# A change to a kernel

A Trainium2 kernel in raw Bass. Each change is traced through the code before it is run; then its result is given, and at the end why.

## The inputs

From the reference program:

~~~python
D_MODEL = 1024
BATCH = 1
SEQ = 256
DEPTH = 2
HEAD_DIM = 64
ROPE_DIM = HEAD_DIM // 4
ROPE_THETA = 500000.0
NORM_EPS = 1e-6
NEG = -1e30
BAND_BLOCK = 128
MAX_POS_OFFSET = 4096
NSA_HEADS = D_MODEL // HEAD_DIM
NSA_KV_HEADS = 4
NSA_GROUP = NSA_HEADS // NSA_KV_HEADS
CMP_BLOCK = 32
CMP_STRIDE = 16
CMP_HIDDEN = 4 * HEAD_DIM
SEL_BLOCK = 64
SEL_TOPN = 8
FORCE_SCORE = 1e4
WIN = 512
NSA_Q_CHUNK = 64
NSA_IN = NSA_HEADS * HEAD_DIM + 6 * NSA_KV_HEADS * HEAD_DIM + 3 * NSA_HEADS
DIL_PATTERNS = ((128, 1), (512, 4), (2048, 16))
N_DIL = len(DIL_PATTERNS)
DIL_HEADS = D_MODEL // HEAD_DIM
DIL_IN = N_DIL * 3 * DIL_HEADS * HEAD_DIM
D_FF = ((8 * D_MODEL + 3 * 256 - 1) // (3 * 256)) * 256
N_NSA_LAYERS = (DEPTH + 1) // 2
N_DIL_LAYERS = DEPTH // 2
kernel_name = 'hybrid_nsa_dilated_swiglu_trunk'
_drawn_inputs = setup_inputs
def setup_inputs(seed: int = 0) -> dict:
    key = jax.random.key(seed)
    ks = jax.random.split(key, 20)
    f32 = jnp.float32
    def nrm(k, shape, fan_in):
        return jax.random.normal(k, shape, f32) * (fan_in ** -0.5)
    def gain(k, shape):
        return 1.0 + 0.02 * jax.random.normal(k, shape, f32)
    nA, nB = N_NSA_LAYERS, N_DIL_LAYERS
    x = jax.random.normal(ks[0], (BATCH, SEQ, D_MODEL), f32)
    positions = (jax.random.randint(ks[1], (BATCH, 1), 0, MAX_POS_OFFSET, jnp.int32)
                 + jnp.arange(SEQ, dtype=jnp.int32)[None, :])
    return {
        'x': x,
        'positions': positions,
        'norm_mix_pre': gain(ks[2], (DEPTH, D_MODEL)),
        'norm_mix_post': gain(ks[3], (DEPTH, D_MODEL)),
        'norm_ffn_pre': gain(ks[4], (DEPTH, D_MODEL)),
        'norm_ffn_post': gain(ks[5], (DEPTH, D_MODEL)),
        'ffn_w_gu': nrm(ks[6], (DEPTH, D_MODEL, 2 * D_FF), D_MODEL),
        'ffn_w_down': nrm(ks[7], (DEPTH, D_FF, D_MODEL), D_FF),
        'nsa_w_in': nrm(ks[8], (nA, D_MODEL, NSA_IN), D_MODEL),
        'nsa_cmp_pos': 0.1 * jax.random.normal(ks[9], (nA, CMP_BLOCK, HEAD_DIM), f32),
        'nsa_cmp_wk1': nrm(ks[10], (nA, CMP_BLOCK * HEAD_DIM, CMP_HIDDEN), CMP_BLOCK * HEAD_DIM),
        'nsa_cmp_wk2': nrm(ks[11], (nA, CMP_HIDDEN, HEAD_DIM), CMP_HIDDEN),
        'nsa_cmp_wv1': nrm(ks[12], (nA, CMP_BLOCK * HEAD_DIM, CMP_HIDDEN), CMP_BLOCK * HEAD_DIM),
        'nsa_cmp_wv2': nrm(ks[13], (nA, CMP_HIDDEN, HEAD_DIM), CMP_HIDDEN),
        'nsa_w_o': nrm(ks[14], (nA, NSA_HEADS * HEAD_DIM, D_MODEL), NSA_HEADS * HEAD_DIM),
        'dil_w_in': nrm(ks[15], (nB, D_MODEL, DIL_IN), D_MODEL),
        'dil_w_o': nrm(ks[16], (nB, DIL_HEADS * HEAD_DIM, D_MODEL), DIL_HEADS * HEAD_DIM),
    }
def setup_inputs(seed=0):
    import zlib
    import numpy as np
    out = dict(_drawn_inputs(seed))
    spreads = {}
    factors = {'norm_ffn_post': 3.511}
    for name, (base, spread) in spreads.items():
        noise = np.random.default_rng([zlib.crc32(name.encode()), seed]).standard_normal(out[name].shape)
        drawn = base * np.exp(spread * noise) if base else spread * noise
        out[name] = __import__('jax').numpy.asarray(drawn.astype(out[name].dtype))
    for name, factor in factors.items():
        out[name] = (out[name] * factor).astype(out[name].dtype)
    return out
~~~

## The kernel

This version passes the check below. Parts that the changes do not touch are left out, as marked.

~~~python
from contextlib import ExitStack
import numpy as np
import concourse.bass as bass
from concourse import mybir
ALU = mybir.AluOpType
ACT = mybir.ActivationFunctionType
AX = mybir.AxisListType.X
F32 = mybir.dt.float32
F32R = mybir.dt.float32r
BF16 = mybir.dt.bfloat16
I32 = mybir.dt.int32
P = 128
D = 1024
S = 256
MT = S // P
KT = D // P
DH = 64
H = D // DH
HK = 4
G = H // HK
FF = 2816
FJ = FF // 256
EPS = 1e-6
NEG = -1e30
SCALE = DH ** -0.5
ROT = DH // 4
THETA = 500000.0
CMP, STRIDE = 32, 16
NC = (S - CMP) // STRIDE + 1
PIECE = 2048
XT_PITCH = S + 16
RING = 7
PAIRS_NSA = MT * H // 2
AHEAD = 3
TWO_PI = 6.283185307179586
MAGIC = 12582912.0
INF = 3.0e38
RS_MAGIC, RS_A, RS_K = float(0x5F210000), 1.207094421068867, 1.3861413103946667
N_CMPKV, N_SEL, N_WIN, N_Q0, N_W1, N_Q1, N_NSAO = 0, 2, 4, 6, 8, 10, 12
N_FFN0 = 16
FFN_PIECES = 3 * FJ
N_DIL = N_FFN0 + FFN_PIECES
N_DILO = N_DIL + 36
N_FFN1 = N_DILO + 4
N_END = N_FFN1 + FFN_PIECES
DIL_G = 4
DIL_N = 384
QK, V01, V2 = "qk", "v01", "v2"
def dil_chunks(g):
    qk = [(QK, p) for p in range(3)]
    if g == 0:
        return qk + [(V01, 0), (V2, 0)]
    return [(V01, 0)] + [(V2, 0)] * (g == 2) + qk
class Tile:
    def __init__(self, e, g, chunk, kind, pat, m, qk_no):
        self.e, self.g, self.chunk, self.kind, self.pat, self.m, self.qk_no = e, g, chunk, kind, pat, m, qk_no
def dil_tiles():
    tiles, chunk, qk_no = [], 0, 0
    for g in range(DIL_G):
        kinds = dil_chunks(g)
        order = [(i, m) for i in range(len(kinds)) for m in range(MT)]
        if g == 0:
            order[1], order[2] = order[2], order[1]
        for i, m in order:
            kind, pat = kinds[i]
            tiles.append(Tile(len(tiles), g, chunk + i, kind, pat, m, qk_no if kind == QK else None))
            qk_no += kind == QK
        chunk += len(kinds)
    return tiles
TILES = dil_tiles()
LAST_E = len(TILES)
N_TURNS = sum(x.kind == QK for x in TILES)
def pair_start(g, t):
    slots = [2 * x.e for x in TILES if x.g == g + 1]
# ... lines 75 to 80 stand in the diff
    def __add__(self, k):
        return Piece(self.n0 + k)
    @property
    def slot(self):
        return self.n0 % RING
    def loaded(self):
        return 16 * (self.n0 // RING + 1)
    @property
    def woven(self):
        if N_DIL <= self.n0 < N_DILO:
            return True
        for first in (N_FFN0, N_FFN1):
            k = self.n0 - first
            if 0 <= k < FFN_PIECES - 1:
                return k < 2 or (k - 2) % 3 < 2
        return False
    @property
    def split_no(self):
        return self.n0 - 2 if self.n0 >= N_Q1 else self.n0
    def halves(self, k):
        return 2 * self.split_no + k
def view(t, off, dims, p0=0, n=P):
    width = int(np.prod(t.shape[1:]))
    return bass.AP(t, p0 * width + off, [[width, n]] + [list(d) for d in dims])
def build(nc, x, positions, norm_mix_pre, norm_mix_post, norm_ffn_pre, norm_ffn_post, ffn_w_gu,
          ffn_w_down, nsa_w_in, nsa_cmp_pos, nsa_cmp_wk1, nsa_cmp_wk2, nsa_cmp_wv1, nsa_cmp_wv2,
          nsa_w_o, dil_w_in, dil_w_o, out):
    ctx = ExitStack()
    with ctx:
        place = [(int(nc.sbuf_base) + 31) // 32 * 32]
        def sb(name, shape, dt=F32, at=None):
            size = int(np.prod(shape[1:])) * mybir.dt.size(dt)
            if at is None:
                at = place[0]
                place[0] = (at + size + 31) // 32 * 32
            assert at + size <= nc.sbuf_usable_end, name
            return nc.alloc_sbuf_tensor_at(name, shape, dt, offset=at)
        def zone(size):
            at = place[0]
            place[0] = at + size
            return at
        at_hi = place[0]
        w_hi = sb("w_hi", [P, RING, PIECE], F32R)
        w1_k = sb("w1_k", [P, RING, PIECE], at=at_hi)
        at_lo = zone(RING * PIECE * 4)
        w_lo = sb("w_lo", [P, RING, PIECE], F32R, at=at_lo)
        w_raw = sb("w_raw", [P, RING, PIECE], at=at_lo)
        h = sb("h", [P, MT, D])
        at_tmp = zone(MT * D * 4)
        tmp = sb("tmp", [P, MT, D], at=at_tmp)
        probs = sb("probs", [P, 4, 512], at=at_tmp)
        pair = sb("pair", [P, 2, HK, S], at=at_tmp)
        xt_hi = sb("xt_hi", [P, KT, XT_PITCH], F32R)
        xt_lo = sb("xt_lo", [P, KT, XT_PITCH], F32R)
        at_gp = zone(D * 4)
        g_post = sb("g_post", [P, D], at=at_gp)
        w2k = sb("w2k", [P, 2, 2, DH], at=at_gp)
        w2v = sb("w2v", [P, 2, DH], at=at_gp + 1024)
        hid_k = sb("hid_k", [P, 2, 64], at=at_gp + 1536)
        e_hid = sb("e_hid", [P, 256], at=at_gp + 2048)
        gates_t = sb("gates_t", [48, S], at=at_gp + 2048)
        hid_r = sb("hid_r", [P, 256], at=at_gp + 3072)
        rows = [sb("rows_mix", [16, P], at=at_gp + 3072), sb("rows_rest", [32, P], at=at_gp + 3584)]
        at_a = zone(45056)
        q_t = sb("q_t", [P, H // 2, S], at=at_a)
        gw_hi = sb("gw_hi", [P, KT, P], F32R, at=at_a)
        gw_lo = sb("gw_lo", [P, KT, P], F32R, at=at_a + 4096)
        gw_raw = sb("gw_raw", [P, KT, P], at=at_a + 12288)
        qu_t = sb("qu_t", [P, H // 4, S], at=at_a + 8192)
        tb = sb("tb", [P, 16, 2, HK, 16], at=at_a + 12288)
        probs_b = sb("probs_b", [P, 4, 512], at=at_a + 12288)
        k_both = sb("k_both", [P, 2, HK, S], at=at_a + 20480)
        v_nsa = sb("v_nsa", [P, 2, MT, HK * DH], at=at_a + 28672)
        vc_bd = sb("vc_bd", [64, HK, G * DH], at=at_a + 32768)
        pc_t = sb("pc_t", [64, 2 * HK, P], at=at_a + 36864)
        junk_nsa = [sb("junk_nsa0", [P, D], at=at_a + 8192), sb("junk_nsa1", [P, D], at=at_a + 40960)]
        stage_nsa = sb("stage_nsa", [P, MT, 512], at=at_a + 40960)
        qk_t = sb("qk_t", [P, 4, 4, S], at=at_a)
        v0 = sb("v0", [P, 2, MT, 4 * DH], at=at_a + 16384)
        v12 = sb("v12", [P, 3, MT, 2, 4 * DH], at=at_a + 20480)
# ... lines 161 to 228 left out
        def pair_units(g, t):
            return 8 * g + 2 * t, 8 * g + 2 * t + 1
# ... lines 231 to 306 left out
        def _(sp):
# ... lines 308 to 373 left out
            for g in range(DIL_G):
# ... lines 375 to 462 left out
        def _(act):
# ... lines 464 to 727 left out
                    for s in range(2):
                        step(it * 2 + (2 + s), Piece(n0 + 8 + 6 * it + 3 * s))
                j, nx = FJ - 1, Piece(n0 + 3 * FJ - 1)
                split(nx)
                ht_out(j - 1, 1)
                split(nx + 1, (0,))
                silu_step(j, 0)
                split(nx + 1, (1,))
                ht_out(j, 0)
                split(nx + 2, (0,))
                post_squares(b + 1, 0)
                split(nx + 2, (1,))
                silu_step(j, 1)
                ht_out(j, 1)
                if layer == 0:
                    xt_out(2, 0, 0, 1)
                    xt_out(2, 0, 1, 1)
                    h_squares(2, 0)
                post_squares(b + 1, 1)
                split(n0 + FFN_PIECES + 2)
            attend(16)
            split(17, (1,))
            post_squares(1, 0, (0,))
            pt_out_nsa(turns_nsa(15))
            ot_hi_nsa(3, 0, 3)
            pt_out_nsa(turns_nsa(15) + 1)
            post_squares(1, 0, (1,))
            split(18, (0,))
            ot_hi_nsa(3, 3, 4)
            split(18, (1,))
            xt_out(1, 0, 0, 2)
            split(19, (0,))
            xt_out(1, 0, 1, 2)
            split(19, (1,))
            post_squares(1, 1)
            h_squares(1, 0)
            ffn(0, N_FFN0)
            def dil_evac(x):
                act.wait_ge(proj_done[1], x.e + 1)
                b = x.e % 2
                if x.kind == QK:
                    if x.e in (0, 2):
                        act.wait_ge(rs_ready[2], x.m + 1)
                    ins = act.activation(stage_dil[:, x.qk_no % 2, :], bank(b), ACT.Copy, scale=rs[:, x.m:x.m + 1])
                elif x.kind == V01:
                    if x.g == 0 and x.m == 0:
                        act.wait_ge(rs_perm_ready, 2)
                    ins = act.activation(v0[:, x.g % 2, x.m, :], bank(b, 0, 256), ACT.Copy,
                                         scale=rs_perm[:, x.m:x.m + 1])
                    if x.g % 2 == 0:
                        for cls in range(2):
                            ins = act.activation(v12[:, x.g % 3, x.m, cls, :], bank(b, 256, 256), ACT.Copy,
                                                 scale=rs_v[:, 0, cls, x.m:x.m + 1])
                else:
                    for cls in range(2):
                        ins = act.activation(v12[:, (x.g + 1) % 3, x.m, cls, :], bank(b, 256, 256), ACT.Copy,
                                             scale=rs_v[:, 1, cls, x.m:x.m + 1])
                ins.then_inc(proj_out[1], 1)
            def dil_turn_out(x):
                if x.kind != QK:
                    return
                act.wait_ge(turned[1], x.qk_no + 1)
                at = qk_slot(x.g, x.pat) * 4 * S
                src = (2 + x.qk_no % 2) * 512
                for hp in range(2):
                    act.activation(view(qk_t, at + hp * S + 32 * x.m, [[P, 2], [64, 2], [1, 32]]),
                                   view(ps, src + P * hp, [[1, 2], [2, 2], [4, 32]]), ACT.Copy, scale=-SCALE)
                at, src = at + 2 * S, src + 2 * P
                if x.pat == 2 and x.m == 0:
                    act.activation(view(qk_t, at + P - 1, [[S, 2], [P, 2], [1, 1]]),
                                   view(ps, src, [[P, 2], [1, 2], [2, 1]]), ACT.Copy)
                    ins = act.activation(view(qk_t, at, [[S, 2], [P, 2], [1, 63]]),
                                         view(ps, src + 2, [[P, 2], [1, 2], [2, 63]]), ACT.Copy)
                else:
                    ins = act.activation(view(qk_t, at + x.m * 64 - (x.pat == 2), [[S, 2], [P, 2], [1, 64]]),
                                         view(ps, src, [[P, 2], [1, 2], [2, 64]]), ACT.Copy)
                ins.then_inc(turn_out[1], 1)
            def dil_pt_out(w):
                act.wait_ge(pt_psum[1], w + 1)
                act.activation(p_t2[:, w % 2, 0:DIL_N], bank(PT_BANK, 0, DIL_N), ACT.Copy).then_inc(pt_out[1], 1)
            def dil_ot_hi(g, c=0, n=S):
# ... lines 809 to 822 stand in the diff
            n = N_DIL + AHEAD
            split(n)
            dil_evac(TILES[0])
            xt_out(2, 1, 0, 1)
            xt_out(2, 1, 1, 1)
            dil_turn_out(TILES[0])
            dil_evac(TILES[1])
            h_squares(2, 1)
            split(n + 1)
            split(n + 2)
            dil_turn_out(TILES[1])
            dil_evac(TILES[2])
            split(n + 3)
            dil_turn_out(TILES[2])
            for e in range(4, LAST_E):
                k = 2 * TILES[e].chunk + TILES[e].m
                dil_evac(TILES[e - 1])
                split(n + k, (0,))
                dil_attend(2 * e)
                dil_turn_out(TILES[e - 1])
                split(n + k, (1,))
                dil_attend(2 * e + 1)
            def exp_of(t, odd):
                exp_unit(pair_units(3, t)[odd])
            def pt_of(t, odd):
                dil_pt_out(pair_units(3, t)[odd])
            n = N_DILO
            dil_evac(TILES[-1])
            split(n + 3, (0,))
            dil_turn_out(TILES[-1])
            split(n + 3, (1,))
            exp_of(0, 0)
            exp_of(0, 1)
            split(n + 4, (0,))
            exp_of(1, 0)
            pt_of(0, 0)
            exp_of(1, 1)
            pt_of(0, 1)
            split(n + 4, (1,))
            exp_of(2, 0)
            pt_of(1, 0)
            exp_of(2, 1)
            pt_of(1, 1)
            dil_ot_hi(3, 0, P)
            exp_of(3, 0)
            pt_of(2, 0)
            exp_of(3, 1)
            pt_of(2, 1)
            split(n + 5, (0,))
            post_squares(3, 0)
            pt_of(3, 0)
            pt_of(3, 1)
            dil_ot_hi(3, P, P)
            split(n + 5, (1,))
            split(n + 6, (0,))
            xt_out(3, 0, 0, 3)
            split(n + 6, (1,))
            xt_out(3, 0, 1, 3)
            post_squares(3, 1)
            h_squares(3, 0)
            split(n + 7)
            ffn(1, N_FFN1)
        @block.vector
        def _(dve):
            done = [0]
            def link(ins):
                done[0] += 1
                ins.then_inc(dve_step, 1)
                dve.wait_ge(dve_step, done[0])
            def split(n, halves=(0, 1)):
                if isinstance(n, int):
                    n = Piece(n)
                if n.n0 >= N_END:
                    return
                for k in halves:
                    dve.wait_ge(hi_ready, n.halves(k + 1))
                    c = 1024 * k
                    dve.tensor_tensor(w_lo[:, n.slot, c:c + 1024], w_raw[:, n.slot, c:c + 1024],
                                      w_hi[:, n.slot, c:c + 1024].bitcast(F32), ALU.subtract)\
                       .then_inc(lo_ready, 1)
            def rsqrt(totals, dst):
                v, hv, hk, y, t, y15 = (nt[:, i:i + 1] for i in range(6))
                if len(totals) == 1:
                    link(dve.tensor_scalar(v, totals[0], D * EPS, None, ALU.add))
                else:
                    link(dve.scalar_tensor_tensor(v, totals[0], D * EPS, totals[1], ALU.add, ALU.add))
                dve.tensor_scalar(hv, v, -0.5, None, ALU.mult)
                link(dve.tensor_scalar(y.bitcast(I32), v.bitcast(I32), -0.5, RS_MAGIC, ALU.mult, ALU.add))
                link(dve.scalar_tensor_tensor(t, y, hv, y, ALU.mult, ALU.mult))
                dve.tensor_scalar(hk, hv, RS_K * RS_K, None, ALU.mult)
                link(dve.scalar_tensor_tensor(y, t, RS_A, y, ALU.add, ALU.mult))
                dve.tensor_scalar(y15, y, 1.5 * RS_K * float(D) ** 0.5, None, ALU.mult)
                link(dve.scalar_tensor_tensor(t, y, hk, y, ALU.mult, ALU.mult))
                link(dve.scalar_tensor_tensor(t, t, 5.0 / 3.0, t, ALU.add, ALU.mult))
                return dve.scalar_tensor_tensor(dst, t, 1.25, y15, ALU.add, ALU.mult)
            def h_rs(b, m):
                dve.wait_ge(sq_h[b], m + 1)
                rsqrt([ssq[:, m:m + 1]], rs[:, m:m + 1]).then_inc(rs_ready[b], 1)
                dve.wait_ge(rs_ready[b], m + 1)
            def xt_lo_out(b, m, half, gain):
                dve.wait_ge(xt_hi_ready[b], 2 * m + half + 1)
                for k in range(4):
# ... lines 925 to 1266 left out
            def dil_mask(g, t):
                for w in pair_units(g, t):
# ... lines 1269 to 1274 left out
            def dil_norm(g, t, odd):
                norm_unit(pair_units(g, t)[odd])
# ... lines 1277 to 1280 left out
            def dil_attend(s, late):
                if not late:
                    for g, t in pairs_at(s, 1):
                        dil_norm(g, t, 0)
                    for g, t in pairs_at(s, 0):
                        dil_mask(g, t)
                else:
                    for g, t in pairs_at(s, 1):
                        dil_norm(g, t, 1)
                    for g, t in pairs_at(s, 4):
# ... lines 1291 to 1362 left out
        def _(pe):
# ... lines 1364 to 1800 left out
                if layer == 0:
                    turn_h2(0, 0)
                    turn_h2(0, 1)
                down(j, 1, end, last=True)
                owed[0] = 1
            ffn(0, N_FFN0)
            def turn_rs():
                pe.wait_ge(rs_ready[2], 2)
                for m in range(MT):
                    for par in range(2):
                        ins = pe.matmul(ps[64 * m:64 * m + 64, 7, par:par + 1],
                                        view(ident, par, [[2, 64]]), rs[:, m:m + 1], start=True, stop=True)
                ins.then_inc(rs_turned, 1)
            def wrap_rs():
                pe.wait_ge(rs_perm_ready, 1)
                pe.matmul(bank(7, MT, MT), ident[:, 1:P + 1], rs_perm[:, :], start=True, stop=True)\
                  .then_inc(rs_wrapped, 1)
            def dil_gemm(x, mid, need=None):
                if x.e >= 2:
                    pe.wait_ge(proj_out[1], x.e - 1)
                if x.e >= 2 and mixes_until(x.e - 2):
                    pe.wait_ge(v_mixed, mixes_until(x.e - 2))
                if x.kind == V2:
                    pe.wait_ge(xt_padded, 1)
                gemm(x.e % 2, x.m, Piece(N_DIL + 2 * x.chunk), x.m == 0, x.m == 1, done=proj_done[1],
                     cols={QK: None, V01: slice(x.m, S, 2), V2: slice(x.m + 2, S + 2, 2)}[x.kind],
                     need=need, mid=mid)
            def dil_turn(x):
                if x.kind != QK:
                    return
                pe.wait_ge(roped[1], x.qk_no + 1)
                if x.qk_no >= 2:
                    pe.wait_ge(turn_out[1], x.qk_no - 1)
                for k in range(4):
                    ins = turn(2 + x.qk_no % 2, k, stage_dil[:, x.qk_no % 2, P * k:P * k + P])
                ins.then_inc(turned[1], 1)
            def head(g, pat, t, j, c, n, step=1):
                return view(qk_t, (qk_slot(g, pat) * 4 + 2 * t + j // 2) * S + c, [[step, n]],
                            p0=DH * (j % 2), n=DH)
            def dil_scores(g, t):
                (m, hp), ws = dil_unit(t), pair_units(g, t)
                if ws[0] >= 2:
                    pe.wait_ge(masked[1], ws[0])
                for odd, w in enumerate(ws):
                    j = 2 * hp + odd
                    mm(bank(score_bank(w), 0, S), head(g, 0, 0, j, m * P, P), head(g, 0, 1, j, 0, S), True, True)
                for pat in (1, 2):
                    for cls in range(2):
                        for odd, w in enumerate(ws):
                            j, c = 2 * hp + odd, cls if pat == 1 else 1 - cls
                            ins = mm(ps[64 * cls:64 * cls + 64, score_bank(w), 256 + c:DIL_N:2],
                                     head(g, pat, 0, j, m * P + 64 * cls, 64), head(g, pat, 1, j, m * P + c, 64, 2),
                                     True, True)
                            if pat == 2 and cls:
                                ins.then_inc(scores[1], 1)
            def dil_turn_probs(w):
                pe.wait_ge(normed[1], w + 1)
                if w >= 1:
                    pe.wait_ge(pt_out[1], w)
                for k in range(3):
                    ins = turn(PT_BANK, k, probs[:, w % 4, P * k:P * k + P])
                ins.then_inc(pt_psum[1], 1)
            def dil_pv(g, t):
                (m, hp), ws = dil_unit(t), pair_units(g, t)
                if t == 0 and g:
                    pe.wait_ge(ot_ready[1], g)
                pe.wait_ge(pt_out[1], ws[1] + 1)
                c = OT_BANK * 512 + hp * S + m * P
                for mk in range(MT):
                    for odd, w in enumerate(ws):
                        at = (2 * hp + odd) * DH
                        mm(view(ps, c, [[1, 2], [2, 64]], p0=DH * odd, n=DH), v0[:, g % 2, mk, at:at + DH],
                           p_t2[:, w % 2, P * mk:P * mk + P], mk == 0, False, skip_group_check=True)
                for cls in range(2):
                    for odd, w in enumerate(ws):
                        at = (2 * hp + odd) * DH
                        ins = mm(view(ps, c + cls, [[2, 64]], p0=DH * odd, n=DH), v12[:, g % 3, m, cls, at:at + DH],
                                 p_t2[:, w % 2, 256 + 64 * cls:320 + 64 * cls], False, True, skip_group_check=True)
                if t == 3 or (g, t) == (3, 1):
                    ins.then_inc(pv_done[1], 1)
# ... lines 1881 to 1894 stand in the diff
                def mid():
                    dil_attend(2 * e + 1)
                    if e > 4:
                        dil_turn(TILES[e - 1])
                return mid
            dil_gemm(TILES[0], None, need=need(0))
            turn_h2(1, 0)
            turn_h2(1, 1)
            dil_gemm(TILES[1], None)
            dil_turn(TILES[0])
            dil_gemm(TILES[2], None, need=need(1))
            dil_turn(TILES[1])
            dil_gemm(TILES[3], None)
            dil_turn(TILES[2])
            turn_rs()
            for e in range(4, LAST_E):
                dil_attend(2 * e)
                dil_gemm(TILES[e], between(e))
                if e == 4:
                    wrap_rs()
                    dil_turn(TILES[3])
            n = N_DILO
            def o_dil(m, c, kts):
                def need(m, kt):
                    if kt % 2 == 0:
                        pe.wait_ge(ot_ready[1], kt // 2 + 1 + (m if kt == 6 else 0))
                    return ot_home(kt)
                o_part(3, n, m, c, kts, need)
            def probs_of(t, odd):
                dil_turn_probs(pair_units(3, t)[odd])
            o_dil(0, 0, (0, 1, 2))
            dil_turn(TILES[-1])
            o_dil(0, 0, (3, 4, 5))
            pe.wait_ge(turn_out[1], N_TURNS)
            dil_scores(3, 0)
            o_dil(0, 1, (0, 1, 2))
            dil_scores(3, 1)
            o_dil(0, 1, (3,))
            probs_of(0, 0)
            o_dil(0, 1, (4, 5))
            probs_of(0, 1)
            o_dil(1, 0, (0,))
            dil_scores(3, 2)
            o_dil(1, 0, (1,))
            dil_pv(3, 0)
            probs_of(1, 0)
            o_dil(1, 0, (2,))
            probs_of(1, 1)
            o_dil(1, 0, (3, 4))
            dil_scores(3, 3)
            dil_pv(3, 1)
            o_dil(1, 0, (5,))
            probs_of(2, 0)
            o_dil(1, 1, (0,))
            probs_of(2, 1)
            o_dil(0, 0, (6, 7))
            o_dil(0, 1, (6, 7))
            dil_pv(3, 2)
            probs_of(3, 0)
            o_dil(1, 1, (1, 2))
            probs_of(3, 1)
            o_dil(1, 1, (3,))
            dil_pv(3, 3)
            o_dil(1, 1, (4, 5))
            turn_h0(3, 0)
            o_dil(1, 0, (6, 7))
            turn_h0(3, 1)
            o_dil(1, 1, (6, 7))
            ffn(1, N_FFN1)
_IN = ["x", "positions", "norm_mix_pre", "norm_mix_post", "norm_ffn_pre", "norm_ffn_post", "ffn_w_gu",
       "ffn_w_down", "nsa_w_in", "nsa_cmp_pos", "nsa_cmp_wk1", "nsa_cmp_wk2", "nsa_cmp_wv1",
       "nsa_cmp_wv2", "nsa_w_o", "dil_w_in", "dil_w_o"]
def kernel(**inputs):
    import concourse.bacc as bacc
    from concourse.bass_utils import run_bass_kernel_spmd
    nc = bacc.Bacc("TRN2", target_bir_lowering=False, num_devices=1)
    arrays, args = {}, []
    for name in _IN:
        a = np.ascontiguousarray(inputs[name])
        arrays[f"in_{name}"] = a
# ... lines 1975 to 1980 left out
~~~

## The check

Each version is built for the chip and then run in the instruction-level simulator with its race detector on. The run must end, and the outputs must be finite and agree with the reference within bounds. A version can fail by a data race, a semaphore race, a deadlock, NaN or inf, wrong values, a read of memory that it has not written, or a refusal by the build. The simulator fills memory that was never written with NaN and refuses most reads of bytes that still belong to an earlier tile.

## Change 1, to the kernel above

~~~diff
--- before.py
+++ after.py
@@ -75,6 +75,10 @@
     return slots[0] + 2 + (3 if len(slots) == 8 else 4) * t
 def pairs_at(s, phase):
     return [(g, t) for g in range(DIL_G - 1) for t in range(4) if pair_start(g, t) + phase == s]
+def value_phase(g, t):
+    return 3 if t < 3 and pair_start(g, 1) - pair_start(g, 0) == 3 else 4
+def values_at(s):
+    return [(g, t) for g in range(DIL_G - 1) for t in range(4) if pair_start(g, t) + value_phase(g, t) == s]
 class Piece:
     def __init__(self, n0):
         self.n0 = n0
@@ -809,14 +813,14 @@
                 act.wait_ge(pv_done[1], g + 1 + c // P)
                 act.activation(ot_dst(g, 0, c, n), ot_src(c, n), ACT.Copy).then_inc(ot_hi[1], 1)
             def dil_attend(s):
+                for g, t in pairs_at(s, 3):
+                    dil_pt_out(pair_units(g, t)[1])
                 for g, t in pairs_at(s, 0):
                     exp_unit(pair_units(g, t)[0])
                 for g, t in pairs_at(s, 1):
                     exp_unit(pair_units(g, t)[1])
                 for g, t in pairs_at(s, 2):
                     dil_pt_out(pair_units(g, t)[0])
-                for g, t in pairs_at(s, 3):
-                    dil_pt_out(pair_units(g, t)[1])
                 for g, t in pairs_at(s, 4):
                     if t == 3:
                         dil_ot_hi(g)
@@ -1881,14 +1885,18 @@
             def dil_attend(s):
                 for g, t in pairs_at(s, 2):
                     dil_turn_probs(pair_units(g, t)[0])
-                for g, t in pairs_at(s, 4):
-                    dil_pv(g, t)
+                for g, t in pairs_at(s, 3):
+                    dil_turn_probs(pair_units(g, t)[1])
+                for g, t in values_at(s):
+                    if value_phase(g, t) == 4:
+                        dil_pv(g, t)
                 for g, t in pairs_at(s, 0):
                     if t == 0:
                         pe.wait_ge(turn_out[1], 6 * (g + 1))
                     dil_scores(g, t)
-                for g, t in pairs_at(s, 3):
-                    dil_turn_probs(pair_units(g, t)[1])
+                for g, t in values_at(s):
+                    if value_phase(g, t) == 3:
+                        dil_pv(g, t)
             def need(m):
                 return lambda half: pe.wait_ge(xt_ready[2], 2 * m + half + 1)
             def between(e):
~~~

### Trace

1. The diff in order.
 - New `value_phase` and `values_at`: pure Python, choosing the slot at which `dil_pv` is issued.
 - ACT `dil_attend`: `dil_pt_out` of the odd unit (PT_BANK, `p_t2`, `pt_out[1]`) moves from fourth to first within a slot.
 - PE `dil_attend`: the odd `dil_turn_probs` moves ahead of the scores. `dil_pv` runs before the scores at phase 4 or after them at phase 3 (OT_BANK, `p_t2`, waits on `pt_out[1]`).

2. Schedule numbers. `dil_chunks` gives 5, 4, 5, 4 chunks, so groups own tiles e 0–9, 10–17, 18–27, 28–35. `pair_start` for g=0 takes group 1's eight slots from 20: 22, 25, 28, 31. For g=1 it takes ten slots from 36: 38, 42, 46, 50. For g=2 it takes 58, 61, 64, 67. The spacing is 3 for g=0 and 2, so `value_phase` is 3 there for t=0,1,2, and 4 for t=3 and all of g=1. Hence `dil_pv` runs at s=25, 28, 31, 35 for g=0, at 42, 46, 50, 54 for g=1, and at 61, 64, 67, 71 for g=2. The loops cover s=8 to 71, so no pair is dropped.

3. PT_BANK handover in the first trip, g=0 t=0, units 0 and 1. At s=24 PE turns unit 0 and ACT copies it, so `pt_out[1]` becomes 1. At s=25 PE turns unit 1 after `pt_out[1]` >= 1 and raises `pt_psum[1]` to 2. Does moving this turn before the scores break a dependency? It waits only on `normed[1]` >= 2 and `pt_out[1]` >= 1, and the printed DVE code puts that odd norm at phase 1, s=23. Nothing there depends on the scores of s=25.

4. `p_t2` reuse: could unit 2 overwrite slot 0 before `dil_pv(0,0)` reads it? Unit 2 is turned at s=27, after PV on PE's queue, and ACT's copy waits on that turn's `pt_psum[1]`. The Trainium skill's TensorE page states that matmuls start and complete in program order, so the earlier PV has read its operands. This suspicion is closed.

5. The new closeness: `dil_pv` and the ACT copy it needs now share a slot. `pe.wait_ge(pt_out[1], ws[1] + 1)` is met only by `dil_pt_out(ws[1])` in ACT's `dil_attend` of the same s. Where does each engine place an odd slot?
 - PE: `dil_gemm(TILES[e], between(e))`, whose `mid` runs `dil_attend(2 * e + 1)` and then `dil_turn(TILES[e - 1])`.
 - ACT: `dil_attend(2 * e)`, `dil_turn_out(TILES[e - 1])`, a split, then `dil_attend(2 * e + 1)`.

 So on an odd slot ACT must finish turn_out of tile e-1 first, while PE issues that tile's turn afterwards.

6. First trip, s=25, e=12: tile 11 is V01 (group 1 opens with V01 at e 10 and 11). Both `dil_turn` and `dil_turn_out` return at `x.kind != QK`. ACT reaches `dil_attend(25)`, copies unit 1, and `pt_out[1]` becomes 2; PV proceeds.

7. Second trip, s=28, e=14, even: PE runs `dil_attend(28)` before `dil_gemm(TILES[14])`. ACT reaches its `dil_attend(28)` after `dil_evac(TILES[13])` and half a split, before `dil_turn_out(TILES[13])`. `proj_done` for tile 13 came from the previous gemm. No cycle shows here.

8. Third trip, s=31, e=15, odd: tile 14 is QK (12,13 are pattern 0; 14,15 pattern 1). Its `qk_no` is 6 + 2 = 8.
 - ACT before `dil_attend(31)`: `act.wait_ge(turned[1], x.qk_no + 1)`, that is 9. The ninth increment is the one from PE's `dil_turn(TILES[14])`.
 - PE in `mid`: `dil_attend(31)` comes first. It turns unit 5 (needing `pt_out[1]` >= 5, from ACT's s=30, already passed), then `dil_pv(0, 2)` waits `pt_out[1]` >= 6. Only after that comes `dil_turn(TILES[14])`.
 - The sixth `pt_out[1]` increment is `dil_pt_out(5)`, in ACT's `dil_attend(31)`, behind the wait for 9.

 PE therefore waits on ACT and ACT on PE. Could another increment meet either wait? In the printed code `turned[1]` is raised only in `dil_turn`, once per QK tile, and `pt_out[1]` only in `dil_pt_out`. Neither can. Moving the copy to the head of `dil_attend` does not carry it past `dil_turn_out`.

9. Why the old order escaped: PV of t=2 ran at s=32, when PE had issued `dil_turn(TILES[14])` and ACT could already pass `dil_attend(31)`. The same shape recurs at s=61 and 67; at 61, e=30, tile 29 is V01 and harmless, while at 67, e=33, tile 32 is QK.

10. Weighing: the cycle at s=31 rests on in-order waits of two queues and holds on every schedule. The reordered PT_BANK and `p_t2` uses in earlier slots are ordered by semaphores, so nothing printed fails before it. The forecast is a deadlock with PE at `pt_out[1]` >= 6 and ACT at `turned[1]` >= 9.

Verdict before the run: it deadlocks (chance of passing: 3 in 100).

### Result

The version deadlocked.

~~~text
DeadlockException: Deadlock detected!
simulate(): machine quiescent with 47 timeline(s) still parked — deadlock:
  core 0 I-1564: parked on SemWait { wait: SyncWait { sync_type: semaphore, id: 199, ant_name: Some("turned1"), wait_mode: sem_ge_imm, wait_value: Some(9), wait_reg: None }, receive_overhead_ns: 8 }
  core 0 I-3349: parked on SemWait { wait: SyncWait { sync_type: semaphore, id: 114, ant_name: Some("hi_ready"), wait_mode: sem_ge_imm, wait_value: Some(132), wait_reg: None }, receive_overhead_ns: 7 }
[cut]
~~~

## Trying a fix

Step 8 found it: `turned1` at 9 is ACT's `dil_turn_out(TILES[14])`. `hi_ready` at 132 needs piece 67's second half, ACT's next split. PE's parked line is cut. Step 9's slot 67 repeats it. Only such odd slots need phase 4, which leaves both queue orders intact.

~~~diff
--- before.py
+++ after.py
@@ -77,5 +77,7 @@
     return [(g, t) for g in range(DIL_G - 1) for t in range(4) if pair_start(g, t) + phase == s]
 def value_phase(g, t):
-    return 3 if t < 3 and pair_start(g, 1) - pair_start(g, 0) == 3 else 4
+    s = pair_start(g, t) + 3
+    behind_turn = s % 2 == 1 and TILES[s // 2 - 1].kind == QK
+    return 3 if t < 3 and pair_start(g, 1) - pair_start(g, 0) == 3 and not behind_turn else 4
 def values_at(s):
     return [(g, t) for g in range(DIL_G - 1) for t in range(4) if pair_start(g, t) + value_phase(g, t) == s]
~~~

`dil_pv(0, 2)` moves to slot 32 and `dil_pv(2, 2)` to 68, one slot after their copies and before `p_t2` is refilled at 33 and 69. Slots 25, 28, 61 and 64 keep phase 3: their ACT copies wait on no later turn. All twelve values stay scheduled once. The left-out waits of `exp_unit` and the splits are the remaining risk, likely small. Chance of passing: 90 in 100.

The patched version passed the check.

The pass bears out the cure: slot 31's cycle is gone, and slot 67's with it; no run tested slot 67 alone, nor the version on a chip. "Leaves both queue orders intact" is false: PE's order changes, since `dil_pv(0, 2)` and `dil_pv(2, 2)` move to slots 32 and 68. That gives up same-slot values there and keeps them at 25, 28, 61 and 64. The forecast's "likely small" guessed at left-out waits.

## Why change 1 failed

A wait in an in-order queue must not need an increment that another engine issues only behind a wait on this queue's own later work. The rule comes from the code's in-order waits. Before the change, `dil_pv` at phase 4 never shared a slot with the odd copy it reads. The Trainium skill's page on hangs lists unsatisfiable semaphore waits as a cause, so a chip would hang too (not run).

The trace in hindsight. The forecast of a deadlock was right. Step 8 decided it, and step 9 rightly marked s=67 as a second site; the patched version moves the values of both to phase 4. Step 7's even slot s=28 stays at phase 3 in the patched version. The PT_BANK and `p_t2` reorderings of steps 3 and 4 survive there too and passed the simulator; that settles nothing about the chip. Step 3 leans on left-out lines for how the DVE loop calls `dil_attend` with `late`.

To carry over. When a change makes one engine consume a result in the same slot in which another engine produces it, compare both engines' full in-order sequences for that slot, including waits outside the edited function, for each kind of tile and slot parity.
